# A change to a kernel

A Trainium2 kernel in Tile. Each change is traced through the code before it is run; then its result is given, and at the end why.

## The inputs

From the reference program:

~~~python
D_MODEL = 1024
BATCH = 1
SEQ = 512
DEPTH = 2
MEM_LEN = 256
BRANCH_WIDTH = D_MODEL // 2
N_BRANCH = 4
RWKV_HEAD_DIM = 64
RWKV_HEADS = BRANCH_WIDTH // RWKV_HEAD_DIM
RWKV_LORA = 64
RWKV_GN_EPS = 64e-5
MLA_NOPE = 64
MLA_ROPE = 32
MLA_V = 64
MLA_HEADS = BRANCH_WIDTH // MLA_V
MLA_Q_LORA = 3 * D_MODEL // 8
MLA_KV_LORA = D_MODEL // 4
ROPE_THETA = 10000.0
Q_BLOCK = 128
CONV_KERNEL = 31
XATTN_HEADS = 4
XATTN_HEAD_DIM = BRANCH_WIDTH // XATTN_HEADS
DEEPNORM_ALPHA = (2.0 * DEPTH) ** 0.25
DEEPNORM_BETA = (8.0 * DEPTH) ** -0.25
LN_EPS = 1e-5
RMS_EPS = 1e-6
MASK_VALUE = -1e30
RWKV_SHIFT_COLS = 3 * BRANCH_WIDTH + 2 * RWKV_LORA
SPLIT_SIZES = (
    RWKV_SHIFT_COLS, BRANCH_WIDTH,
    MLA_Q_LORA, MLA_KV_LORA, MLA_ROPE, BRANCH_WIDTH,
    2 * BRANCH_WIDTH, BRANCH_WIDTH,
    BRANCH_WIDTH, BRANCH_WIDTH,
    N_BRANCH * D_MODEL,
)
SPLIT_POINTS = tuple(int(s) for s in np.cumsum(SPLIT_SIZES)[:-1])
IN_COLS = int(sum(SPLIT_SIZES))
~~~

The reference program's inputs, by name, type and shape:

~~~text
x: float32 [1, 512, 1024]
mem: float32 [1, 256, 1024]
positions: int32 [1, 512]
w_in: float32 [2, 1024, 10016]
b_gate: float32 [2, 4, 1024]
rwkv_mu: float32 [2, 1664]
rwkv_w0: float32 [2, 512]
rwkv_w2: float32 [2, 64, 512]
rwkv_a0: float32 [2, 512]
rwkv_a2: float32 [2, 64, 512]
rwkv_k_k: float32 [2, 512]
rwkv_k_a: float32 [2, 512]
rwkv_r_k: float32 [2, 8, 64]
rwkv_lnx_g: float32 [2, 512]
rwkv_lnx_b: float32 [2, 512]
mla_q_norm: float32 [2, 384]
mla_w_uq: float32 [2, 384, 768]
mla_kv_norm: float32 [2, 256]
mla_w_ukv: float32 [2, 256, 1024]
conv_w: float32 [2, 31, 512]
conv_b: float32 [2, 512]
conv_ln_g: float32 [2, 512]
conv_ln_b: float32 [2, 512]
xattn_w_mem_kv: float32 [2, 1024, 1024]
w_o_branch: float32 [2, 4, 512, 1024]
w_out: float32 [2, 1024, 1024]
ln_g: float32 [2, 1024]
ln_b: float32 [2, 1024]
~~~

## The kernel

This version passes the check below. Parts that the changes do not touch are left out, as marked.

~~~python
import math
from contextlib import ExitStack
import numpy as np
import concourse.bass as bass
import concourse.tile as tile
from concourse import mybir
from concourse._compat import with_exitstack
F32 = mybir.dt.float32
F32R = mybir.dt.float32r
BF16 = mybir.dt.bfloat16
I32 = mybir.dt.int32
U8 = mybir.dt.uint8
# ... lines 13 to 15 left out
PSUM = bass.MemoryType.PSUM
DRAM = bass.MemoryType.DRAM
LAYERS = 2
SEQ = 512
# ... lines 20 to 25 stand in the diff
LN_EPS = 1e-5
RMS_EPS = 1e-6
# ... lines 28 to 39 left out
_CPARTS = [
    ("ident", 128), ("bones", 128), ("bones2", 2), ("reset", 256), ("invf", 16), ("rn", 8), ("mstr", 64),
# ... lines 42 to 47 left out
    NCST += _c
CH_P, CH_RG, CH_MG, CH_U, CH_CG, CH_XQ, CH_XG, CH_M = 0, 13, 17, 21, 29, 33, 37, 41
# ... lines 50 to 56 stand in the diff
        self.done = {}
        self.seen = {}
        self.slots = {}
    def start(self, eng, outs, ins):
        s = self.clk.get(eng, 0.0)
        for n in outs + ins:
            t, e = self.done.get(n, (0.0, eng))
            s = max(s, t if e == eng else t + self.LAT)
        return s
    def end(self, eng, t, outs, ins):
        for n in outs:
            self.done[n] = (t, eng)
        for n in outs + ins:
            self.seen[n] = max(t, self.seen.get(n, 0.0))
# ... lines 71 to 75 left out
    def dma(self, size, outs, ins):
        t = self.start("DMA", [n for n in outs if self.done.get(n, ("", ""))[1] != "DMA"], ins) + 1700.0 + size / 250.0
        self.end("DMA", t, outs, ins)
    def slot(self, key, bufs, name):
        q = self.slots.setdefault(key, [])
        q.append(name)
        if len(q) > bufs:
            self.done[name] = (self.seen.get(q.pop(0), 0.0), "")
    def spawn(self, gen, t=None):
        self.tasks.append([self.t if t is None else t, gen, None])
    def _step(self, task):
        self.t = task[0]
        try:
            cond = next(task[1])
# ... lines 90 to 93 left out
        task[2] = cond if callable(cond) else None
        if cond == "slack":
            task[2] = lambda: self.clk["DVE"] <= self.now()
    def run(self, stream):
        blocked, over = None, False
        while True:
            for task in self.tasks:
                if task[2] is not None and task[2]():
                    task[2] = None
                    task[0] = max(task[0], self.now())
            free = [x for x in self.tasks if x[2] is None]
            nxt = min(free, key=lambda x: x[0]) if free else None
            if blocked is not None and blocked():
                blocked = None
            idle = over or blocked is not None
            if nxt is not None and (idle or nxt[0] <= self.now()):
                self._step(nxt)
            elif not idle:
                self.t = self.now()
                try:
                    cond = next(stream)
                except StopIteration:
                    over = True
                    continue
                blocked = cond if callable(cond) else None
            elif over and not self.tasks:
                return
            else:
                ahead = max(self.clk.values())
                if self.now() >= ahead:
                    raise RuntimeError("nothing can go on")
                self.clk["PE"] = ahead
# ... lines 126 to 129 left out
class Engine:
    def __init__(self, plan, eng, key):
        self.plan, self.eng, self.key = plan, eng, key
    def __getattr__(self, name):
        f = getattr(self.eng, name)
        def call(*a, **k):
            o = k.get("out", a[0] if a else None)
            i = k.get("in_", k.get("in0", a[1] if len(a) > 1 else o))
            n = 1
            for d in (o if name in ("activation", "copy") or self.key == "POOL" else i).shape[1:]:
# ... lines 140 to 142 left out
            elif self.key == "POOL":
                c = 330 + 200 * n if k.get("op") == ALU.pow else 250 + 1.6 * n
# ... lines 145 to 148 left out
            else:
                c = 65 + 1.04 * n
# ... lines 151 to 161 stand in the diff
        return t
# ... lines 163 to 169 stand in the diff
        for d in rhs.shape[1:]:
            n *= d
        c = (1.667 if rhs.dtype == F32 else 0.4167) * n
# ... lines 173 to 182 stand in the diff
            n *= d
        plan.dma(n, _names(o), _names(i))
        nc.sync.dma_start(o, i)
    def pool(bufs, **k):
        return Space(plan, ctx.enter_context(tc.tile_pool(bufs=bufs, **k)), bufs)
    cp = pool(1, name="cp")
    xp = pool(8, name="xp")
    wp = pool(3, name="wp")
    up = ctx.enter_context(tc.tile_pool(name="up", bufs=U_SLOTS))
    sp = pool(2, name="sp")
    dp = ctx.enter_context(tc.tile_pool(name="dp", bufs=1, space=DRAM))
    pp = pool(2, name="pp", space=PSUM)
    pa = pool(2, name="pa", space=PSUM)
    pg = pool(2, name="pg", space=PSUM)
    pc = pool(1, name="pc", space=PSUM)
    py = pool(1, name="py", space=PSUM)
    def u(name, cols=512, dt=F32, p=128):
        return up.tile([p, cols], dt, tag="u", name=name)
    def st(name, cols, bufs=8, dt=F32):
        return sp.tile([128, cols], dt, tag=f"st{cols}", name=name, bufs=bufs)
# ... lines 203 to 208 left out
    ident, bones, bones2, reset = cc("ident"), cc("bones"), cc("bones2"), cc("reset")
# ... lines 210 to 224 left out
    def constants():
        DMA(cst, A["cst"])
        t = u("lvm32", 192, I32)
        DMA(t, A["lvm"])
        pi = cp.tile([128, 4], I32, tag="pos", name="pos")
        DMA(pi, A["pos"])
        def run():
            V.tensor_copy(lvm, t.rearrange("p (a b) -> p a b", a=3))
            V.tensor_copy(idb, ident)
            V.tensor_copy(causal, cc("causal"))
            yield
        plan.spawn(run(), plan.done[t.tensor.name][0])
        plan.spawn(rotary(pi), 30000.0)
    def params(l):
        prm = cp.tile([128, NP], F32, tag="prm", name=f"prm{l}")
        DMA(prm, A["prm"][l])
        hp = cp.tile([128, NP], F32, tag="hprm", name=f"hprm{l}")
        V.tensor_scalar(out=hp, in0=prm, scalar1=0.5, scalar2=None, op0=ALU.mult)
        om = cp.tile([128, 17], F32, tag="om", name=f"om{l}")
        V.tensor_scalar(out=om[:, 0:13], in0=prm[:, 0:13], scalar1=-1.0, scalar2=1.0, op0=ALU.mult, op1=ALU.add)
        ka = PCOL["k_a"]
        V.tensor_scalar(out=om[:, 13:17], in0=prm[:, ka:ka + 4], scalar1=-0.5, scalar2=1.0, op0=ALU.mult, op1=ALU.add)
# ... lines 247 to 249 left out
    def rotary(pi):
# ... lines 251 to 258 left out
        V.tensor_scalar(out=n, in0=ang, scalar1=1.0 / (2.0 * math.pi), scalar2=magic, op0=ALU.mult, op1=ALU.add)
        V.tensor_scalar(out=n, in0=n, scalar1=magic, scalar2=None, op0=ALU.subtract)
        rest = 2.0 * math.pi
        for p in (6.0, 0.28125, 15.0 / 8192.0, 27.0 / 2 ** 18, None):
            piece = rest if p is None else p
# ... lines 264 to 266 left out
        V.tensor_scalar(out=ang, in0=ang, scalar1=3.1415925, scalar2=-3.1415925, op0=ALU.min, op1=ALU.max)
        S.activation(sin.rearrange("p a b -> p (a b)"), ang, AF.Sin)
        V.scalar_tensor_tensor(out=n, in0=ang, scalar=-1.0, in1=ang, op0=ALU.mult, op1=ALU.max)
        V.tensor_scalar(out=n, in0=n, scalar1=-1.0, scalar2=math.pi / 2, op0=ALU.mult, op1=ALU.add)
        S.activation(cos.rearrange("p a b -> p (a b)"), n, AF.Sin)
# ... lines 272 to 285 stand in the diff
                h, lo = (pool(name + n, cols) for n in "hl")
# ... lines 287 to 295 stand in the diff
        MM(o, ll, rh, start=False, stop=last)
    def project(w, xs, name, cols=512):
        h, lo = w
        ps = pp.tile([128, cols], F32, tag="pp", name="ps_" + name)
        for k in range(8):
            c = slice(128 * k, 128 * k + 128)
# ... lines 302 to 307 stand in the diff
        if isinstance(scale, float):
            G.tensor_scalar(out=dst, in0=src, scalar1=scale, scalar2=eps, op0=ALU.mult, op1=ALU.add)
# ... lines 310 to 314 left out
    X = [None] * (LAYERS + 1)
    MEM = [None] * LAYERS
    TOK = [A["xtok"]] + [None] * LAYERS
    phase = [None]
    def open_phase(name):
        phase[0] = ExitStack()
        return Space(plan, phase[0].enter_context(tc.tile_pool(name=name, bufs=1, reuse_waits="tile")), 1)
    def close_phase():
        phase[0].close()
    def memory_items(l):
        ms = []
        res = {}
        def load(pool):
            for i in range(4):
                raw = u(f"mr{i}_{l}")
                DMA(raw, A["memT"][:, 512 * i:512 * i + 512])
                h, lo = (pool(f"mem{n}{i}_{l}") for n in "hl")
                split(h, lo, raw)
# ... lines 333 to 337 left out
        def keys(h):
            def run(get):
                ps = yield from project((yield from get()), ms, f"mk{h}_{l}", 256)
                S.copy(res["k"][h // 2][:, 256 * (h % 2):256 * (h % 2) + 256], ps)
                yield
            return run
        def vpart(b):
            def run(get):
                wb = [(yield from get()), (yield from get())]
                ps = pp.tile([128, 2, 256], F32, tag="pp", name=f"pmv{b}_{l}")
                for i in range(2):
                    for k in range(8):
                        h, lo = wb[k // 4]
                        c = slice(256 * (k % 4), 256 * (k % 4) + 256)
                        tk = slice(128 * i, 128 * i + 128)
                        mm3(ps[:, i, :], ms[k][0][:, tk], ms[k][1][:, tk], h[:, c], lo[:, c], k == 0, k == 7)
                        if k == 3:
                            yield
# ... lines 356 to 361 stand in the diff
        its = [([(A["w_mk"][l, h], 1024)], keys(h)) for h in range(4)]
        its += [([(A["w_mv"][l, b, kh], 1024) for kh in range(2)], vpart(b)) for b in range(2)]
        return load, its
    def layer_items(l):
        items = []
        L = {}
# ... lines 368 to 372 left out
        def item(blocks, run, ready=None):
            items.append((blocks, run, ready))
        def ch_item(i, name, after, ready=None):
            def run(get):
                ps = yield from project((yield from get()), X[l], name + t_)
                after(ps)
                yield
            item([(A["w_ch"][l, i], 1024)], run, ready)
        def begin(get):
            if l == 0:
                fs, xs = [u(f"x0{k}") for k in range(8)], []
                for k in range(8):
                    DMA(fs[k], A["xT"][:, k, :])
                def splits():
                    for k in range(8):
                        plan.t = max(plan.t, plan.done[fs[k].tensor.name][0])
# ... lines 389 to 393 left out
                    X[0] = xs
                plan.spawn(splits())
            yield lambda: X[l] is not None
# ... lines 397 to 400 left out
            def later():
                DMA(w2a2, A["w2a2"][l])
# ... lines 403 to 405 left out
            plan.spawn(later(), plan.now() + 200.0)
            L["lora"] = L["rp"].tile([128, 512], F32, tag="lora", name="lora" + t_)
        item([], begin)
# ... lines 409 to 415 left out
        ch_item(12, "wlal", wlal)
        def q3(ap, c=4):
            return ap.rearrange("p (c v) -> p c v", c=c)
        def rk2(tag, name, shape, bufs=2):
            return L["rp"].tile([128] + shape, F32, tag=tag, name=name, bufs=bufs)
        def shifted(dst, src, width):
            d = dst.rearrange("p (a b) w -> p a b w", b=2)
            for c2 in range(2):
                for h in range(2):
                    o, i = d[HALF[h], :, c2, :], src[HALF[c2], :, h * width:(h + 1) * width]
                    if c2 == h:
                        S.copy(o, i)
                    else:
# ... lines 429 to 435 stand in the diff
            un = 2 * j + hf
            cs = slice(256 * hf, 256 * hf + 256)
            rr, kr, vr = r[:, cs], k[:, cs], v[:, cs]
            jc = slice(128 * j, 128 * j + 128)
# ... lines 440 to 453 stand in the diff
            V.tensor_tensor_scan(out=cum, data0=reset, data1=th, initial=0.0, op0=ALU.mult, op1=ALU.add)
            kk, sq = rt("kk"), rt("sq")
            S.activation(sq, kr, AF.Square, scale=pr("k_k", j))
            S.activation(kk, kr, AF.Copy, scale=pr("k_k", j))
            yield
            D = dpads[un % 3]
# ... lines 460 to 466 stand in the diff
            bt, kt, w = rt("bt"), rt("kt", "cum"), rt("w")
            V.scalar_tensor_tensor(out=bt, in0=ta, scalar=1.0, in1=kk, op0=ALU.add, op1=ALU.mult)
            V.scalar_tensor_tensor(out=bt, in0=bt, scalar=0.5, in1=E, op0=ALU.mult, op1=ALU.mult)
            S.activation(w, ta, AF.Identity, scale=hp("k_a", j), bias=om[:, 13 + j:14 + j])
            yield
            AR = rk2("AR", "AR" + t, [4, 2, 64])
            V.scalar_tensor_tensor(out=AR[:, :, 0, :], in0=q3(kk), scalar=-1.0, in1=D[:, :, 0:64], op0=ALU.mult, op1=ALU.mult)
# ... lines 474 to 493 stand in the diff
                V.scalar_tensor_tensor(out=M[:, c, :], in0=g0[:, c, 0, :], scalar=rn[:, c:c + 1], in1=cc("mstr"), op0=ALU.mult, op1=ALU.mult)
            bm = cc("bm")
            Mc = rk2("Mc", "Mc" + t, [4, 16], 1)
            V.tensor_scalar(out=Mc, in0=M[:, :, 0:16], scalar1=bm[:, 0:1], scalar2=None, op0=ALU.mult)
            for b in range(1, 4):
                V.scalar_tensor_tensor(out=Mc, in0=M[:, :, 16 * b:16 * b + 16], scalar=bm[:, b:b + 1], in1=Mc, op0=ALU.mult, op1=ALU.add)
            d1, d2 = scr[un % 2]
            DMA(d1.rearrange("(c p t) -> p c t", c=4, t=16), Mc)
            W = L["rp"].tile([32, 16, 16], F32, tag="W", name="W" + t, bufs=2)
# ... lines 503 to 537 stand in the diff
            yield lambda: not L["sub"]
            L["sub"] = True
# ... lines 540 to 554 left out
            zc = rk2("zc", "zc" + t, [2, 4, 16], 1)
            DMA(zc.rearrange("p z c t -> p (z c) t"), d2.rearrange("(z c p t) -> p (z c) t", z=2, c=4, t=16))
            plan.t = max(plan.t, plan.done[zc.tensor.name][0])
            yield
            Z = rk2("Z", "Z" + t, [4, 64])
            T = rk2("T", "T" + t, [4, 64], 1)
            for i, dst in ((1, T), (0, Z)):
                V.tensor_tensor(out=dst.rearrange("p c (b t) -> p c b t", b=4),
# ... lines 563 to 597 stand in the diff
                last = hf == 1 and c == 3
                s0 = state[j]
# ... lines 600 to 608 left out
                for h in HALF:
                    MM(w3[h, 1, :], Z[h, c, :], R[h, :], start=True, stop=True)
# ... lines 611 to 635 left out
            L["chains"] += 1
            mean, var = st("gm" + t, 4), st("gv" + t, 4)
            V.tensor_reduce(out=mean, in_=yb, axis=AX.X, op=ALU.add)
            V.tensor_scalar(out=mean, in0=mean, scalar1=1.0 / 64, scalar2=None, op0=ALU.mult)
            yield
# ... lines 641 to 653 stand in the diff
            yv = L["yr"][j][:, cs].rearrange("p (a b w) -> p a b w", a=2, b=2)
            bv = bon.rearrange("p (a b w) -> p a b w", a=2, b=2)
            for c2 in range(2):
                for h in range(2):
# ... lines 658 to 663 stand in the diff
                close_phase()
                L["rwkv"] = True
        def rkv_items(j):
            rkv = {}
            def take(n, i):
                def after(ps):
                    d = u(f"{n}{j}" + t_)
                    mix(4 * i + j, ps, d)
                    rkv[n] = d
                    if n == "v":
                        L["yr"][j] = u(f"yr{j}" + t_)
                        def both():
                            for hf in range(2):
                                yield lambda: L["next"] == 2 * j + hf and not L["front"] and L["chains"] >= 2 * j + hf - 1
                                L["next"] += 1
                                L["front"] = True
                                plan.spawn(rwkv_unit(j, hf, rkv["r"], rkv["k"], rkv["v"]))
                        plan.spawn(both())
                return after
# ... lines 683 to 688 stand in the diff
            a = u(f"cacc{i}" + t_)
            V.tensor_scalar(out=a, in0=hpad[:, 0:512], scalar1=hp("conv_w", 31 * i), scalar2=pr("conv_b", i), op0=ALU.mult, op1=ALU.add)
            yield
            for k in range(1, 31):
                V.scalar_tensor_tensor(out=a, in0=hpad[:, k:k + 512], scalar=hp("conv_w", 31 * i + k), in1=a, op0=ALU.mult, op1=ALU.add)
                L["taps"][i] = k
# ... lines 695 to 697 left out
            if L["nacc"] == 4:
                yield from conv_norm()
# ... lines 700 to 726 left out
        def conv_items(i):
            d = {}
# ... lines 729 to 740 stand in the diff
            S.activation(P, ps, AF.Exp, bias=nm, accum_out=sm)
# ... lines 742 to 744 left out
        def xhead(h, q):
            yield lambda: MEM[l] is not None and (h == 0 or ymem[h - 1] is not None)
# ... lines 747 to 760 left out
            for mb in range(2):
# ... lines 762 to 766 left out
                S.copy(p, ps)
# ... lines 768 to 774 left out
            S.copy(y, ps)
            ymem[h] = y
        def xq(h):
            def after(ps):
                q = u(f"xq{h}s" + t_)
                S.activation(q, ps, AF.Copy, scale=XSCALE)
                plan.spawn(xhead(h, q))
            return after
        latq, latk, latT = [], [], []
        def m(name, cols, tag, bufs, p=128, dt=F32):
            return L["mp"].tile([p, cols], dt, tag=tag, name=name, bufs=bufs)
        def rope(x1, x2, shape, bc, name):
            ts = [L["mp"].tile([128] + shape, F32, tag=f"rope{len(shape)}_{i}", name=f"{name}{i}") for i in range(4)]
            for i, (x, f) in enumerate(((x1, cos), (x2, sin), (x1, sin), (x2, cos))):
                V.tensor_tensor(out=ts[i], in0=x, in1=bc(f), op=ALU.mult)
            V.tensor_tensor(out=x1, in0=ts[0], in1=ts[1], op=ALU.subtract)
            V.tensor_tensor(out=x2, in0=ts[2], in1=ts[3], op=ALU.add)
        def lat_item(nb):
            def run(get):
                if nb == 0:
                    yield lambda: "rwkv" in L
                    L["mp"] = open_phase(f"mp{l}")
                    for tb in range(4):
                        latq.append(m(f"latq{tb}" + t_, 384, "lq", 4))
                        latk.append(m(f"latk{tb}" + t_, 256, "latk", 4))
                    L["kpe"] = L["mp"].tile([128, 4, 32], F32, tag="kpe", name="kpe" + t_)
                wb = [(yield from get()), (yield from get())]
                for tb in range(4):
                    ps = pp.tile([128, 224], F32, tag="pp", name=f"pl{nb}{tb}" + t_)
                    for k in range(8):
                        h, lo = wb[k // 4]
                        c = slice(224 * (k % 4), 224 * (k % 4) + 224)
                        tk = slice(128 * tb, 128 * tb + 128)
                        mm3(ps, X[l][k][0][:, tk], X[l][k][1][:, tk], h[:, c], lo[:, c], k == 0, k == 7)
                        if k == 3:
                            yield
                    if nb == 0:
                        S.copy(latq[tb][:, 0:224], ps)
                    elif nb == 1:
                        S.copy(latq[tb][:, 224:384], ps[:, 0:160])
                        S.copy(latk[tb][:, 0:64], ps[:, 160:224])
# ... lines 816 to 823 stand in the diff
            ssl = st("ssl" + t_, 8)
            for tb in range(4):
                j1, j2 = u(f"jq{tb}" + t_, 384), u(f"jk{tb}" + t_, 256)
                S.activation(j1, latq[tb], AF.Square, accum_out=ssl[:, 2 * tb:2 * tb + 1])
                S.activation(j2, latk[tb], AF.Square, accum_out=ssl[:, 2 * tb + 1:2 * tb + 2])
                yield
            rsl = st("rsl" + t_, 8)
            rstd_of(rsl, ssl, cc("rn"), RMS_EPS)
            yield
            for tb in range(4):
                V.tensor_scalar(out=latq[tb], in0=latq[tb], scalar1=rsl[:, 2 * tb:2 * tb + 1], scalar2=None, op0=ALU.mult)
                V.tensor_scalar(out=latk[tb], in0=latk[tb], scalar1=rsl[:, 2 * tb + 1:2 * tb + 2], scalar2=None, op0=ALU.mult)
            for i in range(5):
                src, k = (latq, i) if i < 3 else (latk, i - 3)
                g = pr("q_norm", k) if i < 3 else pr("kv_norm", k)
                ps = pa.tile([128, 512], F32, tag="pa", name=f"lt{i}" + t_)
                for tb in range(4):
                    TR(ps[:, 128 * tb:128 * tb + 128], src[tb][:, 128 * k:128 * k + 128])
                yield
                h, lo = u(f"lth{i}" + t_, 512, F32R), u(f"ltl{i}" + t_, 512, F32R)
                S.activation(h, ps, AF.Copy, scale=g)
                V.scalar_tensor_tensor(out=lo, in0=ps, scalar=g, in1=h.bitcast(F32), op0=ALU.mult, op1=ALU.subtract)
                latT.append((h, lo))
            kpe = L["kpe"]
            rope(kpe[:, :, 0:16], kpe[:, :, 16:32], [4, 16], lambda f: f, "rk" + t_)
            yield
            for hh in range(4):
                yield from mla_pair(hh)
            close_phase()
            L["mla"] = True
        ymla = []
        def mla_pair(hh):
# ... lines 856 to 858 left out
            kt = L["mp"].tile([128, 4, 2, 96], F32, tag="kt", name=f"kt{hh}" + t_)
# ... lines 860 to 866 stand in the diff
                ps = pa.tile([128, 2, 192], F32, tag="pa", name=f"pq{hh}{tp}" + t_)
# ... lines 868 to 874 left out
            for tp in range(2):
# ... lines 876 to 882 left out
                S.copy(kt[:, 2 * tp:2 * tp + 2, :, 0:64], ps[:, :, 0:128].rearrange("p a (h d) -> p a h d", h=2))
                S.copy(vt[:, 256 * tp:256 * tp + 256].rearrange("p (a d) -> p a d", a=2), ps[:, :, 128:256])
            rope(qt[:, :, :, 64:80], qt[:, :, :, 80:96], [4, 2, 16],
                 lambda f: f.unsqueeze(2).to_broadcast([128, 4, 2, 16]), f"rq{hh}" + t_)
            V.tensor_copy(kt[:, :, :, 64:96], kpe.unsqueeze(2).to_broadcast([128, 4, 2, 32]))
            yield
            for h in range(2):
                T = []
                for src, n in ((qt, "q"), (kt, "k")):
                    ps = pa.tile([128, 512], F32, tag="pa", name=f"m{n}T{hh}{h}" + t_)
# ... lines 893 to 895 left out
                    d = m(f"{n}T{hh}{h}" + t_, 512, f"{n}T", 2, 96)
                    S.copy(d, ps[0:96])
                    T.append(d)
                yield
                qT, kT = T
# ... lines 901 to 913 left out
                for kb in range(4):
# ... lines 915 to 920 left out
                    S.copy(p, ps)
# ... lines 922 to 925 left out
                    MM(ps[HALF[h], 128 * kb:512], vt[:, 128 * kb + 64 * h:128 * kb + 64 * h + 64], PT[kb], start=kb == 0, stop=kb == 3)
                yield
                S.copy(yo[HALF[h]], ps[HALF[h]])
            ymla.append(yo)
        merged, mcount = [None] * 8, [0] * 4
        def gate_items(base, name, ready, ys, res, op):
            for i in range(4):
                def after(ps, i=i):
                    t = sp.tile([128, 512], F32, tag="tg", name=f"t{name}{i}" + t_)
# ... lines 935 to 946 left out
                    plan.spawn(fin())
                ch_item(base + i, f"{name}{i}", after, lambda i=i: ready(i))
        def merge_items(n, ys):
            for d2 in range(4):
                def run(get, d2=d2):
                    wo = None
                    mcount[n] += 1
                    for b in range(2):
                        d = 2 * d2 + b
                        ps = yield from project((yield from get()), X[l], f"m{n}{d}" + t_)
                        t = sp.tile([128, 512], F32, tag="tg", name=f"tm{n}{d}" + t_)
                        S.activation(t, ps, AF.Tanh, scale=0.5, bias=hp("b_gate", 8 * n + d))
                        yield
                        wh, wl = wo = wo or (yield from get())
                        ps = pp.tile([128, 512], F32, tag="pp", name=f"po{n}{d}" + t_)
                        for k in range(4):
                            c = slice(512 * b + 128 * k, 512 * b + 128 * k + 128)
                            mm3(ps, wh[:, c], wl[:, c], ys[k][0], ys[k][1], k == 0, k == 3)
                            if k == 1:
                                yield
                        if merged[d] is None:
                            mg = u(f"merged{d}" + t_)
                            merged[d] = mg
                            V.scalar_tensor_tensor(out=mg, in0=t, scalar=1.0, in1=ps, op0=ALU.add, op1=ALU.mult)
                        else:
# ... lines 972 to 977 stand in the diff
        def plain(i, y, g):
# ... lines 979 to 984 left out
        def end_items():
            E = {}
            def start(get):
# ... lines 988 to 995 left out
                def affine(ll):
                    res = []
                    for n in ("ln_g", "ln_b"):
                        for i in range(2):
                            b = ep.tile([128, 512], F32, tag=f"{n}{i}{ll}", name=f"{n}{i}_{ll}" + t_)
                            DMA(b, A[n][ll, 512 * i:512 * i + 512].unsqueeze(0).to_broadcast([128, 512]))
# ... lines 1002 to 1004 left out
                if l:
# ... lines 1006 to 1016 left out
                    plan.spawn(residual(), plan.done[ab[3].tensor.name][0])
                else:
# ... lines 1019 to 1025 left out
                    plan.spawn(residual(), plan.done[E["z"][3][1].tensor.name][0])
# ... lines 1027 to 1029 left out
                for d in range(8):
                    h, lo = u(f"mg{d}h" + t_, 512, F32R), u(f"mg{d}l" + t_, 512, F32R)
                    split(h, lo, merged[d])
                    E["m"].append((h, lo))
            item([], start)
            E["n"], E["bs"] = 0, []
            def out_item(cb):
                def run(get):
                    z = E["z"]
                    wb = [(yield from get()), (yield from get())]
                    for tb in range(4):
                        ps = pp.tile([128, 256], F32, tag="pp", name=f"pz{cb}{tb}" + t_)
                        for k in range(8):
                            h, lo = wb[k // 4]
                            c = slice(256 * (k % 4), 256 * (k % 4) + 256)
                            tk = slice(128 * tb, 128 * tb + 128)
                            mm3(ps, E["m"][k][0][:, tk], E["m"][k][1][:, tk], h[:, c], lo[:, c], k == 0, k == 7)
                            if k == 3:
                                yield
                        if E["y"][tb] <= cb // 2:
                            yield lambda: E["y"][tb] > cb // 2
                        zs = z[tb][cb // 2][:, 256 * (cb % 2):256 * (cb % 2) + 256]
                        V.tensor_tensor(out=zs, in0=zs, in1=ps, op=ALU.add)
                        if cb == 0:
                            E["bs"].append(st(f"lbs{tb}" + t_, 24))
# ... lines 1055 to 1060 stand in the diff
                out_item(cb)
            def norm(tb):
# ... lines 1063 to 1102 left out
            if l + 1 < LAYERS:
                load, its = memory_items(l + 1)
                def first(get):
                    load(lambda n: E["ep"].tile([128, 512], F32R, tag=n[:5], name=n))
                    yield
                item([], first)
                for b, r in its:
                    item(b, r)
                def close(get):
                    yield lambda: "done" in E
                    close_phase()
                    X[l + 1] = E["x"]
                item([], close)
        if l == 0:
            load, its = memory_items(0)
            def first(get):
                load(lambda n: u(n, 512, F32R))
                yield
        for j in range(4):
            rkv_items(j)
            if l == j == 0:
                item([], first, lambda: True)
        for nb in range(3):
            lat_item(nb)
        for i in range(4):
            conv_items(i)
        if l == 0:
            for b, r in its:
                item(b, r)
        for h in range(4):
            ch_item(CH_XQ + h, f"xq{h}", xq(h), lambda h=h: MEM[l] is not None and (h < 2 or ymem[h - 2] is not None))
        gate_items(CH_XG, "xg", lambda i: ymem[i] is not None, ymem, Y[3], plain)
# ... lines 1135 to 1137 left out
        gate_items(CH_RG, "rg", lambda i: "rwkv" in L and mcount[2] == 4, L["yr"], Y[0], bias)
# ... lines 1139 to 1143 left out
    def stream(items):
        items, todo, held, runs = list(items), [], [], []
        count, look = [0], [1]
        def pick():
            for n, (blocks, run, ready) in enumerate(items):
                if not blocks and ready is None:
                    return n if n == 0 else None
                if ready is None or ready():
# ... lines 1152 to 1158 stand in the diff
                        return
                    blocks, run, _ = items.pop(n)
                    todo.extend(blocks)
                    runs.append(run)
                    if not blocks:
                        continue
# ... lines 1165 to 1184 stand in the diff
def _pk(a):
    k, n = a.shape
    return a.reshape(k // 128, 128, n).transpose(1, 0, 2)
def _chan(a):
    return a.reshape(-1, 128).T
def _constants():
    c = {}
    r = np.arange(64)
    c["ident"] = np.eye(128, dtype=np.float32)
# ... lines 1194 to 1207 left out
    lvm = np.concatenate([two(low(16)), two(low(16).T), two(low(32).T)], 1).astype(np.int32)
    return cst, lvm
def layout(x, mem, positions, w_in, b_gate, rwkv_mu, rwkv_w0, rwkv_w2, rwkv_a0, rwkv_a2, rwkv_k_k, rwkv_k_a,
           rwkv_r_k, rwkv_lnx_g, rwkv_lnx_b, mla_q_norm, mla_w_uq, mla_kv_norm, mla_w_ukv, conv_w, conv_b,
           conv_ln_g, conv_ln_b, xattn_w_mem_kv, w_o_branch, w_out, ln_g, ln_b):
    L = LAYERS
    a = {}
    a["xT"] = _pk(x[0].T)
    a["xtok"] = x[0].reshape(4, 128, DM).transpose(1, 0, 2)
    a["memT"] = _pk(mem[0].T).reshape(128, 2048)
    a["pos"] = positions[0].reshape(4, 128).T
# ... lines 1219 to 1224 left out
    def tiles(w, cols, kk):
        k, n = w.shape
        t = w.reshape(k // (128 * kk), kk, 128, n // cols, cols)
        return t.transpose(3, 0, 2, 1, 4).reshape(n // cols, k // (128 * kk), 128, kk * cols)
    a["w_ch"] = np.stack([tiles(chm[l], 128, 8)[:, 0] for l in range(L)])
    a["w_lat"] = np.stack([tiles(lat[l], 224, 4).reshape(6, 128, 896) for l in range(L)])
# ... lines 1231 to 1239 left out
    prm = []
    for l in range(L):
        p = {
# ... lines 1243 to 1247 left out
            "conv_w": conv_w[l].T.reshape(4, 128, 31).transpose(1, 0, 2).reshape(128, 124),
            "ln_g": _chan(ln_g[l]), "ln_b": _chan(ln_b[l]),
        }
        prm.append(np.concatenate([p[n] for n, _ in _PARTS], 1))
# ... lines 1252 to 1254 left out
def kernel(**inputs):
    import concourse.bacc as _bacc
    from concourse.bass_utils import run_bass_kernel_spmd as _run
    arrays = layout(**{n: np.asarray(v) for n, v in inputs.items()})
    nc = _bacc.Bacc("TRN2", target_bir_lowering=False, num_devices=1)
    aps = {n: nc.dram_tensor(f"in_{n}_dram", a.shape, mybir.dt.from_np(a.dtype), kind="ExternalInput").ap()
# ... lines 1261 to 1266 left out
~~~

## The check

Each version is built for the chip and then run in the instruction-level simulator with its race detector on. The run must end, and the outputs must be finite and agree with the reference within bounds. A version can fail by a data race, a semaphore race, a deadlock, NaN or inf, wrong values, a read of memory that it has not written, or a refusal by the build. The simulator fills memory that was never written with NaN and refuses most reads of bytes that still belong to an earlier tile. Tile gives a tile its slot at its first write; tiles of one tag take their slots in the order in which the code first writes them, while other ready work may be reordered; a deadlock over slots is found when the kernel is built.

## Change 1, to the kernel above

~~~diff
--- before.py
+++ after.py
@@ -20,6 +20,8 @@
 DM = 1024
 U_SLOTS = 31
 LOOK = 2
+WR = 2
+WH = 3
 ALPHA = (2.0 * LAYERS) ** 0.25
 KAPPA = 0.5 * math.exp(-0.5)
 GN_EPS = 64e-5
@@ -50,7 +52,8 @@
 N_CH = 73
 class Plan:
     LAT = 130.0
-    def __init__(self):
+    def __init__(self, keep):
+        self.keep = keep
         self.clk = {"PE": 0.0, "ACT": 0.0, "DVE": 0.0, "POOL": 0.0}
         self.t = 0.0
         self.tasks = []
@@ -151,11 +154,18 @@
             args = list(a) + list(k.values())
             outs = _names(o, k.get("accum_out"))
             self.plan.op(self.key, c, outs, [x for x in _names(*args) if x not in outs])
-            return f(*a, **k)
+            return self.plan.keep(f(*a, **k))
         return call
 class Space:
     def __init__(self, plan, pool, bufs):
-        self.plan, self.pool, self.bufs = plan, pool, bufs
+        self.plan, self.pool, self.bufs, self.live = plan, pool, bufs, 0
+    def take(self, shape, name, n=1):
+        while self.live > self.bufs - n:
+            yield lambda: self.live <= self.bufs - n
+        self.live += n
+        return [self.tile(shape, F32, "ps", name + "x" * i) for i in range(n)]
+    def free(self, n=1):
+        self.live -= n
     def tile(self, shape, dt, tag, name, bufs=None):
         t = self.pool.tile(shape, dt, tag=tag, name=name, **({} if bufs is None else {"bufs": bufs}))
         self.plan.slot((id(self.pool), tag), bufs or self.bufs, t.tensor.name)
@@ -163,7 +173,7 @@
 @with_exitstack
 def trunk_kernel(ctx: ExitStack, tc: tile.TileContext, A, out, dbg=None):
     nc = tc.nc
-    plan = Plan()
+    plan = Plan(tc.keep_in_program_order)
     V, S, G = Engine(plan, nc.vector, "DVE"), Engine(plan, nc.scalar, "ACT"), Engine(plan, nc.gpsimd, "POOL")
     def MM(o, lhsT, rhs, start, stop):
         n = 1
@@ -173,10 +183,10 @@
         if rhs.dtype == F32 and lhsT.shape[-1] == 64:
             c = max(75.0, c * (0.6 if lhsT.shape[0] == 64 else 0.54))
         plan.op("PE", c, _names(o), _names(lhsT, rhs))
-        nc.tensor.matmul(o, lhsT, rhs, start=start, stop=stop)
+        plan.keep(nc.tensor.matmul(o, lhsT, rhs, start=start, stop=stop))
     def TR(o, i):
         plan.op("PE", 110.0, _names(o), _names(i))
-        nc.tensor.transpose(o, i, ident)
+        plan.keep(nc.tensor.transpose(o, i, ident))
     def DMA(o, i):
         n = 512
         for d in o.shape[1:]:
@@ -272,14 +282,18 @@
     def split(dst_h, dst_l, src):
         S.copy(dst_h, src)
         V.tensor_tensor(out=dst_l, in0=src, in1=dst_h.bitcast(F32), op=ALU.subtract)
+    wlive = {"raw": 0, "hl": 0}
     def weights(src, cols, name, pool=None):
-        raw = wp.tile([128, cols], F32, tag="wr", name=name, bufs=2)
+        wlive["raw"] += 1
+        raw = wp.tile([128, cols], F32, tag="wr", name=name, bufs=WR)
         w = []
         cuts = [slice(0, cols)] if name != "w0" else [slice(256 * i, 256 * i + 256) for i in range(4)]
         for c in cuts:
             DMA(raw[:, c], src[:, c])
         def run():
             if pool is None:
+                yield lambda: wlive["hl"] < WH
+                wlive["hl"] += 1
                 h = wp.tile([128, cols], F32R, tag="wh", name=name + "h")
                 lo = wp.tile([128, cols], F32R, tag="wl", name=name + "l")
             else:
@@ -287,9 +301,12 @@
             for c in cuts:
                 split(h[:, c], lo[:, c], raw[:, c])
                 yield
+            wlive["raw"] -= 1
             w.extend((h, lo))
         plan.spawn(run(), plan.done[raw.tensor.name][0])
         return w
+    def free(n=1):
+        wlive["hl"] -= n
     def mm3(o, lh, ll, rh, rl, first, last):
         MM(o, lh, rl, start=first, stop=False)
         MM(o, lh, rh, start=False, stop=False)
@@ -302,6 +319,7 @@
             mm3(ps, h[:, c], lo[:, c], xs[k][0], xs[k][1], k == 0, k == 7)
             if k % 2 and k < 7:
                 yield
+        free()
         return ps
     def rstd_of(dst, src, scale, eps):
         n = src.shape[-1]
@@ -356,6 +374,7 @@
                     yield
                 for i in range(2):
                     S.copy(res["v"][i][:, 256 * b:256 * b + 256], ps[:, i, :])
+                free(2)
                 if b == 1:
                     MEM[l] = (res["k"], res["v"])
             return run
@@ -429,7 +448,7 @@
                         V.tensor_copy(o, i)
         state = [None] * 4
         L["yr"] = [None] * 4
-        L["units"] = L["chains"] = L["next"] = L["read"] = 0
+        L["units"] = L["chains"] = L["next"] = L["read"] = L["read_y"] = 0
         L["sub"] = L["front"] = False
         def rwkv_unit(j, hf, r, k, v):
             t = f"_{l}_{j}_{hf}"
@@ -440,14 +459,14 @@
             w2a2, lora, om = L["w2a2"], L["lora"], L["om"]
             def rt(name, tag=None):
                 return rk2(tag or name, name + t, [256], 1)
-            zw = pg.tile([128, 256], F32, tag="pg", name="zw" + t)
+            zw, za = yield from pg.take([128, 256], "zw" + t, 2)
             MM(zw, w2a2[0:64, jc], lora[0:64, cs], start=True, stop=True)
-            za = pg.tile([128, 256], F32, tag="pg", name="za" + t)
             MM(za, w2a2[64:128, jc], lora[64:128, cs], start=True, stop=True)
             yield
             th, ta = rt("th"), rt("ta")
             S.activation(th, zw, AF.Tanh, scale=0.5, bias=hp("w0", j))
             S.activation(ta, za, AF.Tanh, scale=0.5, bias=hp("a0", j))
+            pg.free(2)
             V.tensor_scalar(out=th, in0=th, scalar1=1.0, scalar2=KAPPA, op0=ALU.add, op1=ALU.mult)
             yield
             cum = rt("cum")
@@ -460,7 +479,7 @@
             S.activation(D[:, :, 1:65], q3(cum), AF.Exp, scale=-1.0)
             E = rt("E", "th")
             S.activation(E, cum, AF.Exp)
-            ss = pg.tile([128, 2, 2], F32, tag="pg", name="ss" + t)
+            ss, = yield from pg.take([128, 2, 2], "ss" + t)
             for c in range(2):
                 MM(ss[:, c, :], sq[:, 128 * c:128 * c + 128], bones2, start=True, stop=True)
             yield
@@ -474,20 +493,21 @@
             V.tensor_tensor(out=AR[:, :, 1, :], in0=q3(rr), in1=D[:, :, 1:65], op=ALU.mult)
             yield
             def gram(src, n):
-                ps = pg.tile([128, 4, 2, 64], F32, tag="pg", name=n + t)
+                ps, = yield from pg.take([128, 4, 2, 64], n + t)
                 for c in range(4):
                     for h in HALF:
                         MM(ps[h, c, :, :], src[h, 64 * c:64 * c + 64], AR[h, c, :, :], start=True, stop=True)
                 return ps
-            g0 = gram(bt, "g0")
             s1 = st("s1" + t, 4)
             V.tensor_scalar(out=s1.rearrange("p (a b) -> p a b", a=2), in0=ss, scalar1=1e-24, scalar2=None, op0=ALU.max)
+            pg.free()
             V.reciprocal(s1, s1)
             rn = rk2("rn", "rn" + t, [4])
             rnv, s1v = rn.rearrange("p (a b) -> p a b", b=2), s1.rearrange("p (a h) -> p a h", h=2)
             for c2 in range(2):
                 for h in range(2):
                     V.tensor_copy(rnv[HALF[h], :, c2], s1v[HALF[c2], :, h])
+            g0 = yield from gram(bt, "g0")
             yield
             M = rk2("M", "M" + t, [4, 64])
             for c in range(4):
@@ -503,35 +523,40 @@
             DMA(W.rearrange("p a b -> p (a b)"), d1.rearrange("(q e) -> q e", q=32))
             P = rk2("P", "P" + t, [4, 64])
             V.tensor_tensor(out=P, in0=g0[:, :, 1, :], in1=cc("minc").unsqueeze(1).to_broadcast([128, 4, 64]), op=ALU.mult)
+            pg.free()
             V.tensor_tensor(out=w, in0=w, in1=kr, op=ALU.mult)
             yield
             V.tensor_tensor(out=kt, in0=w, in1=E, op=ALU.mult)
-            g1 = gram(kt, "g1")
+            g1 = yield from gram(kt, "g1")
             rb = rt("rb", "sq")
             V.scalar_tensor_tensor(out=rb, in0=rr, scalar=pr("r_k", j), in1=w, op0=ALU.mult, op1=ALU.mult)
             yield
             NQ = rk2("NQ", "NQ" + t, [4, 2, 64])
             mask = cst[:, CCOL["mstr"][0]:CCOL["minc"][1]].rearrange("p (a b) -> p a b", a=2)
             V.tensor_tensor(out=NQ, in0=g1, in1=mask.unsqueeze(1).to_broadcast([128, 4, 2, 64]), op=ALU.mult)
-            bo = pg.tile([128, 256], F32, tag="pg", name="bo" + t)
+            pg.free()
+            bo, = yield from pg.take([128, 256], "bo" + t)
             MM(bo, bones, rb, start=True, stop=True)
             yield
             bon = rk2("bon", "bon" + t, [256], 3)
             V.tensor_tensor(out=bon, in0=bo, in1=vr, op=ALU.mult)
+            pg.free()
             bk = rk2("bk", "bk" + t, [2, 4, 64])
             vt = rk2("vt", "vt" + t, [4, 64])
-            ps = pg.tile([128, 2, 2, 128], F32, tag="pg", name="tb" + t)
+            ps, = yield from pg.take([128, 2, 2, 128], "tb" + t)
             for x, src in enumerate((bt, kt)):
                 for c in range(2):
                     TR(ps[:, x, c, :], src[:, 128 * c:128 * c + 128])
             yield
             shifted(bk.rearrange("p x c w -> p (x c) w"), ps.rearrange("p x c w -> p (x c) w"), 64)
-            yield
-            ps = pg.tile([128, 2, 128], F32, tag="pg", name="tv" + t)
+            pg.free()
+            yield
+            ps, = yield from pg.take([128, 2, 128], "tv" + t)
             for c in range(2):
                 TR(ps[:, c, :], vr[:, 128 * c:128 * c + 128])
             yield
             shifted(vt, ps, 64)
+            pg.free()
             L["read"] += hf
             L["front"] = False
             plan.t = max(plan.t, plan.done[W.tensor.name][0])
@@ -563,35 +588,37 @@
                                 in0=zc[:, i].unsqueeze(2).to_broadcast([128, 4, 4, 16]),
                                 in1=bm.unsqueeze(1).unsqueeze(3).to_broadcast([128, 4, 4, 16]), op=ALU.mult)
             yield
-            def each(name, lhs, rhs):
-                ps = pg.tile([128, 4, 64], F32, tag="pg", name=name + t)
+            def each(ps, lhs, rhs):
                 for c in range(4):
                     for h in HALF:
                         MM(ps[h, c, :], lhs[h, c, :], rhs[h, c, :], start=True, stop=True)
-                return ps
             def lv(i):
                 return lvm[:, i, :].unsqueeze(1).to_broadcast([128, 4, 64])
-            ps = each("x0", M, T)
-            yield
-            Xs = rk2("X", "X0" + t, [4, 64], 1)
-            S.copy(Xs, ps)
-            yield
-            dT = each("dt", Z, Xs)
-            dz = each("dz0", Xs, Z)
-            yield
-            V.copy_predicated(T, lv(0), dT)
-            V.copy_predicated(Z, lv(1), dz)
-            yield
-            ps = each("x1", M, T)
-            yield
-            Xs = rk2("X", "X1" + t, [4, 64], 1)
-            S.copy(Xs, ps)
-            yield
-            dz = each("dz1", Xs, Z)
-            yield
-            V.copy_predicated(Z, lv(2), dz)
+            for i in range(2):
+                ps, = yield from pg.take([128, 4, 64], f"x{i}" + t)
+                each(ps, M, T)
+                yield
+                Xs = rk2("X", f"X{i}" + t, [4, 64], 1)
+                S.copy(Xs, ps)
+                pg.free()
+                yield
+                if i == 0:
+                    dT, dz = yield from pg.take([128, 4, 64], f"dt{i}" + t, 2)
+                    each(dT, Z, Xs)
+                    each(dz, Xs, Z)
+                    yield
+                    V.copy_predicated(T, lv(0), dT)
+                    V.copy_predicated(Z, lv(1), dz)
+                    pg.free(2)
+                else:
+                    dz, = yield from pg.take([128, 4, 64], f"dz{i}" + t)
+                    each(dz, Xs, Z)
+                    yield
+                    V.copy_predicated(Z, lv(2), dz)
+                    pg.free()
+                yield
             L["sub"] = False
-            yield lambda: L["chains"] == un
+            yield lambda: L["chains"] == un and L["read_y"] == un
             yb = py.tile([128, 4, 64], F32, tag="py", name="yb" + t)
             for c in range(4):
                 first = hf == 0 and c == 0
@@ -641,13 +668,14 @@
             yc, ys = rt("yc"), rt("ys")
             V.tensor_tensor(out=q3(yc), in0=yb, in1=mean.unsqueeze(2).to_broadcast([128, 4, 64]), op=ALU.subtract)
             S.activation(ys, yc, AF.Square)
+            L["read_y"] += 1
             yield
             V.tensor_reduce(out=var, in_=q3(ys), axis=AX.X, op=ALU.add)
             rs = st("gr" + t, 4)
             rstd_of(rs, var, 1.0 / 64, GN_EPS)
             yield
             V.tensor_tensor(out=q3(yc), in0=q3(yc), in1=rs.unsqueeze(2).to_broadcast([128, 4, 64]), op=ALU.mult)
-            ps = pg.tile([128, 2, 128], F32, tag="pg", name="ty" + t)
+            ps, = yield from pg.take([128, 2, 128], "ty" + t)
             for c in range(2):
                 TR(ps[:, c, :], yc[:, 128 * c:128 * c + 128])
             yield
@@ -658,6 +686,8 @@
                     V.scalar_tensor_tensor(
                         out=yv[HALF[h], :, c2, :], in0=ps[HALF[c2], :, 64 * h:64 * h + 64],
                         scalar=pr("lnx_g", j)[HALF[h]], in1=bv[HALF[h], :, c2, :], op0=ALU.mult, op1=ALU.add)
+                if c2 == 1:
+                    pg.free()
                 yield
             L["units"] += 1
             if L["units"] == 8:
@@ -683,6 +713,7 @@
             for i, n in enumerate("rkv"):
                 ch_item(4 * i + j, f"{n}{j}", take(n, i), lambda: L["read"] >= j)
         cacc = [None] * 4
+        L["vals"] = L["glus"] = 0
         L["nacc"], L["taps"] = 0, [0] * 4
         yconv = []
         def taps(i, hpad):
@@ -729,12 +760,14 @@
             def glu(ps):
                 d["t"] = sp.tile([128, 512], F32, tag="tg", name=f"tglu{i}" + t_)
                 S.activation(d["t"], ps, AF.Tanh, scale=0.5)
+                L["glus"] += 1
             def val(ps):
                 hpad = hpads[i % 2]
                 V.scalar_tensor_tensor(out=hpad[:, 30:542], in0=d["t"], scalar=1.0, in1=ps, op0=ALU.add, op1=ALU.mult)
                 plan.spawn(taps(i, hpad))
-            ch_item(CH_U + 4 + i, f"glu{i}", glu, lambda: i < 2 or L["taps"][i - 2] >= 20)
-            ch_item(CH_U + i, f"val{i}", val, lambda: i < 2 or L["taps"][i - 2] == 30)
+                L["vals"] += 1
+            ch_item(CH_U + 4 + i, f"glu{i}", glu, lambda: L["vals"] == i and (i < 2 or L["taps"][i - 2] >= 20))
+            ch_item(CH_U + i, f"val{i}", val, lambda: L["glus"] > i and (i < 2 or L["taps"][i - 2] == 30))
         def normalise(P, ps, tag):
             nm, sm = st("nm" + tag, 1), st("sm" + tag, 1)
             V.tensor_reduce(out=nm, in_=ps, axis=AX.X, op=ALU.max, negate=True)
@@ -816,8 +849,10 @@
                     else:
                         S.copy(latk[tb][:, 64:256], ps[:, 0:192])
                         S.copy(L["kpe"][:, tb, :], ps[:, 192:224])
-                    if nb == 2 and tb == 3:
-                        plan.spawn(latents())
+                    if tb == 3:
+                        free(2)
+                        if nb == 2:
+                            plan.spawn(latents())
                     yield
             item([(A["w_lat"][l, 2 * nb + kh], 896) for kh in range(2)], run, lambda: "rwkv" in L)
         def latents():
@@ -860,7 +895,10 @@
             vt = m(f"mv{hh}" + t_, 512, "mv", 2)
             def lq(name, cols):
                 return m(name, cols, "lq", 4, 128, F32R)
+            yield lambda: wlive["raw"] < WR
             wq = weights(A["w_uq"][l, hh], 576, f"uq{hh}" + t_, lq)
+            while wlive["raw"] == WR:
+                yield lambda: wlive["raw"] < WR
             wk = weights(A["w_ukv"][l, hh], 512, f"ukv{hh}" + t_, lq)
             yield lambda: wq and wk
             for tp in range(2):
@@ -972,6 +1010,7 @@
                             mt = sp.tile([128, 512], F32, tag="mt", name=f"mt{n}{d}" + t_)
                             V.scalar_tensor_tensor(out=mt, in0=t, scalar=1.0, in1=ps, op0=ALU.add, op1=ALU.mult)
                             V.tensor_tensor(out=merged[d], in0=merged[d], in1=mt, op=ALU.add)
+                        free(b)
                         yield
                 blocks = [(A["w_ch"][l, CH_M + 8 * n + 2 * d2], 1024), (A["w_o"][l, n, d2], 1024), (A["w_ch"][l, CH_M + 8 * n + 2 * d2 + 1], 1024)]
                 item(blocks, run, lambda: all(y is not None for y in ys))
@@ -1055,6 +1094,8 @@
                         V.bn_stats(E["bs"][tb][:, 6 * cb:6 * cb + 6], zs)
                         if cb == 3:
                             plan.spawn(norm(tb))
+                        if tb == 3:
+                            free(2)
                         yield
                 item([(A["w_out"][l, 2 * cb + kh], 1024) for kh in range(2)], run)
             for cb in range(4):
@@ -1152,7 +1193,7 @@
                     return n
             return None
         def prefetch():
-            while len(held) < look[0]:
+            while len(held) < look[0] and wlive["raw"] < WR:
                 if not todo:
                     n = pick()
                     if n is None:
@@ -1165,20 +1206,23 @@
                 held.append(weights(*todo.pop(0), f"w{count[0]}"))
                 count[0] += 1
         def get():
-            if not held:
+            while not held:
                 prefetch()
+                if not held:
+                    yield lambda: wlive["raw"] < WR
+            if not held[0]:
+                yield lambda: held[0]
             w = held.pop(0)
             prefetch()
-            if not w:
-                yield lambda: w
             return w
         while items or runs:
             prefetch()
             if not runs:
                 yield lambda: pick() is not None
                 continue
-            run = runs[0]
-            yield from run(get)
+            for cond in runs[0](get):
+                prefetch()
+                yield cond
             runs.pop(0)
             look[0] = LOOK
     plan.run(stream([it for l in range(LAYERS) for it in layer_items(l)]))
~~~

### Trace

1. Hunks in order.
 - WR=2 and WH=3 name the slot counts of `wr` and of `wh`/`wl` (pool wp, bufs=3).
 - Plan, Engine, MM and TR pass each compute instruction to `tc.keep_in_program_order`. DMAs are not passed.
 - Space gains `take`/`free`, with the single tag "ps".
 - `weights` counts `raw` and `hl`. `free` is called in project, vpart, lat, merge and out_item.
 - rwkv_unit takes its pg banks with `take`, g0 moves below the rn copies, and the level solve becomes a loop.
 - `read_y` gates yb. glu and val gain `vals`/`glus`. mla_pair waits on `raw`.
 - prefetch stops at raw == WR, get waits in a loop, and stream calls prefetch at every yield.

2. What keeping the order means. Before, ready work could pass a stalled instruction. Now, if an ACT copy needs a slot whose last reader is a PE matmul, and that matmul needs an ACT copy emitted later, neither can start. The Trainium skill's PSUM page says the ScalarE and VectorE queues are strict FIFO and matmuls start in program order. Each slot writer must therefore be emitted after the old tile's last reader, or at least have no such cycle.

3. pg: can three banks be live? `take` loops on `self.live > self.bufs - n`, with bufs 2. For n=2 it goes on only at live 0, for n=1 at live ≤ 1. It rechecks after every wake-up and adds to live with no yield between test and increment. zw/za: 0→2, both Tanh reads, then free(2). ss: +1, and the max into s1 reads it before free. g0: freed after M and P have read it. g1: freed after NQ. bo: freed after bon. tb and tv: freed after `shifted`. No unit asks for a bank while holding one, so no hold-and-wait exists. The loop pairs x0 (free), dT/dz (free 2), x1 (free), dz1 (free). ty is freed at c2 == 1, after both c2 rounds have read it. pg closes.

4. Does the moved g0 lose data? ss is read into s1 before its free, and g0 is first read by the M loop after `yield from gram(bt, "g0")`. bt and AR are already written. T and Z in the loop keep the old order: both X0 products, both predicated copies, then x1 from M and T. Operands are unchanged. Closed.

5. yb: py has one buffer. The old unit's reads of yb are the mean reduce and the subtract into yc; `L["read_y"] += 1` follows the subtract. The next unit waits for `L["read_y"] == un`, so its first matmul is emitted after those reads. Counts 0..7 match the unit number. Closed.

6. hl balance. project: +1/-1. vpart: two gets, free(2) after the copies. lat and out_item: free(2) at tb == 3, after the last matmul. merge: the gate weights are freed by project, and wo by `free(b)`, 0 then 1. All balanced; the mla weights use their own pool and are not counted.

7. Is the limit WH held at every moment? The code is `yield lambda: wlive["hl"] < WH`, then `wlive["hl"] += 1`, with no recheck, unlike `take`. In Plan.run every blocked task's condition is tested at the top of a trip, and only one task is stepped per trip. Let conversion tasks C and D both be due (times ≤ now) with hl = 2. Trip a steps C, which yields its lambda. Trip b finds it true, clears it and sets C's time to now; D has the smaller time and is stepped. Trip c finds D's lambda true, since hl is still 2, and clears it. The same trip c then steps C: hl=3. When D is stepped, hl=4. Nothing refuses it, so a fourth wh/wl pair goes into three slots.

8. Can hl be 2 with C and D both pending? In lat, `wb = [(yield from get()), (yield from get())]` pops A and B, both live, so hl=2. Each pop is followed by prefetch, and look is 2, so C and D are loaded as raw. Their times are the raw slots' last use plus about 130 + 1700 + 512*896/250 = 3665 ns. Those last uses are the subtracts of A and B, at least 65 + 1.04*896 = 997 ns apart on DVE. One stream step in lat is 12 matmuls of 0.4167*224 = 93 ns, 1120 ns. Both times can fall inside one step, and now() also jumps by `self.clk["PE"] = ahead`. out_item and vpart have the same form, with steps of 1280 ns against about 1130 ns. The coincidence is possible in many places, certain in none from the printed lines, since op() and now() are partly left out.

9. What would follow. D's `S.copy(h, ...)` is put on ACT needing the slot of A. A is read by matmuls k<4 of tb = 0..3. pp has two banks, so tb=2 needs the `S.copy(latq[0]...)` of tb=0. About 3.7 us after the pops the stream is near tb=1, so some evacuations come after D's copy on ACT. ACT waits for PE at tb=3, and PE waits for an ACT copy behind it: a cycle over slots.

10. raw: in mla_pair the first `yield lambda: wlive["raw"] < WR` is not rechecked, while the second is a `while`. stream's prefetch can fill raw between wake-up and step. A third wr tile then makes a DMA wait for a split; the DMA is not on a kept compute queue and the split usually goes on. Weaker than step 9.

11. tag "tg", two buffers. glu(i) keeps t until val(i). The new terms stop glu(i+1) before val(i), so conv alone holds one. But glu is allowed at 20 taps and val at 30, and `pick` may take later items between. Gate or merge tiles there would have only the other slot, since the waiting t keeps its own until val. The later items first in the list are memory keys and xq, which take no tg, so this needs an unlucky order.

12. pa and the 31-slot u pool get no counter, though their writers are now in order too. xhead and mla_pair each hold one pa tile at a time as far as printed, two in all; the middle parts are left out. u lifetimes cannot be formed from the printed lines.

13. Values: no arithmetic changes and no new unwritten reads appear; synchronisation stays with the framework, so races are unlikely. The remaining risk is a cycle over slots that the build would find, first at the unrechecked hl gate and then at the ungated pools. The gates elsewhere are careful, so a pass remains quite possible; the forecast leans slightly to a deadlock.

Verdict before the run: it deadlocks (chance of passing: 49 in 100).

### Result

The version deadlocked.

~~~text
DeadlockException: Deadlock detected!
Tile prm1_8953 (needed by I-8954, InstDMACopy from kernel.py::195) is waiting for a slot of tag 'prm' of pool 'cp' (bufs=1); all of that tag's slots are held by prm0_176.
Tile w54h_4885 (needed by I-4887, InstTensorCopy from kernel.py::157) is waiting for a slot of tag 'wh' of pool 'wp' (bufs=3); all of that tag's slots are held by w51h_4786, w52h_4821, w53h_4881.
Tile w56_4987 (needed by I-4988, InstDMACopy from kernel.py::195) is waiting for a slot of tag 'wr' of pool 'wp' (bufs=2); all of that tag's slots are held by w54_4866, w55_4985.
Tile pl02_0_4933 (needed by I-4934, InstMatmult from kernel.py::186) is waiting for a slot of tag 'pp' of pool 'pp' (bufs=2); all of that tag's slots are held by pl00_0_4868, pl01_0_4907.
If the tiles on a line above must be live at the same time, raise bufs= for their tag or give some of them another tag.
  line 1307, in kernel: with tile.TileContext(nc) as tc:
~~~

## Why change 1 failed

Another version passed the same check. Against the failing version:

~~~diff
--- before.py
+++ after.py
@@ -292,7 +292,8 @@
             DMA(raw[:, c], src[:, c])
         def run():
             if pool is None:
-                yield lambda: wlive["hl"] < WH
+                while wlive["hl"] == WH:
+                    yield lambda: wlive["hl"] < WH
                 wlive["hl"] += 1
                 h = wp.tile([128, cols], F32R, tag="wh", name=name + "h")
                 lo = wp.tile([128, cols], F32R, tag="wl", name=name + "l")
@@ -397,6 +398,7 @@
                 after(ps)
                 yield
             item([(A["w_ch"][l, i], 1024)], run, ready)
+        mcount = [0] * 4
         def begin(get):
             if l == 0:
                 fs, xs = [u(f"x0{k}") for k in range(8)], []
@@ -854,7 +856,7 @@
                         if nb == 2:
                             plan.spawn(latents())
                     yield
-            item([(A["w_lat"][l, 2 * nb + kh], 896) for kh in range(2)], run, lambda: "rwkv" in L)
+            item([(A["w_lat"][l, 2 * nb + kh], 896) for kh in range(2)], run, lambda: "rwkv" in L and mcount[2] >= 3)
         def latents():
             ssl = st("ssl" + t_, 8)
             for tb in range(4):
@@ -895,7 +897,8 @@
             vt = m(f"mv{hh}" + t_, 512, "mv", 2)
             def lq(name, cols):
                 return m(name, cols, "lq", 4, 128, F32R)
-            yield lambda: wlive["raw"] < WR
+            while wlive["raw"] == WR:
+                yield lambda: wlive["raw"] < WR
             wq = weights(A["w_uq"][l, hh], 576, f"uq{hh}" + t_, lq)
             while wlive["raw"] == WR:
                 yield lambda: wlive["raw"] < WR
@@ -965,7 +968,7 @@
                 yield
                 S.copy(yo[HALF[h]], ps[HALF[h]])
             ymla.append(yo)
-        merged, mcount = [None] * 8, [0] * 4
+        merged = [None] * 8
         def gate_items(base, name, ready, ys, res, op):
             for i in range(4):
                 def after(ps, i=i):
@@ -1218,7 +1221,7 @@
         while items or runs:
             prefetch()
             if not runs:
-                yield lambda: pick() is not None
+                yield lambda: wlive["raw"] < WR and pick() is not None
                 continue
             for cond in runs[0](get):
                 prefetch()
~~~

The fault is the unrechecked gate in `weights`: `yield lambda: wlive["hl"] < WH`, then `wlive["hl"] += 1`. The item with nb = 0 holds w51 and w52, both converted before its first matmul, so hl is 2. Tile pl00_0 is 4868; twelve matmuls (k = 0 to 3) take the ids up to the yield, and w53h_4881 and w54h_4885 follow at once. No `free` comes between them, so w54's task must have passed the test before w53's task added; hl became 3, then 4, with three wh slots.

The copy I-4887 into w54h therefore stands on ACT before the `S.copy(latq[tb][:, 0:224], ps)` of tb = 0. It waits for w51h, which the matmuls up to tb = 3 still read. pl02_0 waits for a pp slot, held by pl00_0 and pl01_0, whose evacuation copies stand behind I-4887. PE and ACT wait on each other. The lines for w56 and prm1 are likely consequences: w54's raw slot waits for the split that cannot run.

The deciding rule comes from the code and the message: with `keep_in_program_order`, a writer that finds all of its tag's slots held must not precede, on its own engine, an instruction that the last readers of those tiles need. `while wlive["hl"] == WH:` around the yield retests before the increment, with no yield between. It cures this over-admission. The passing version also holds the lat items until `mcount[2] >= 3` and changes two raw waits; whether the retest alone would pass is not shown.

On a chip. The build stops while the instructions are being ordered, so no program exists and nothing reaches a chip.

The trace in hindsight. Steps 7 to 9 decided it: two tasks woken at hl = 2, a fourth pair, and a cycle through ACT, PE and pp. Step 8 is confirmed for lat. One statement of step 9 is false. Step 9: "About 3.7 us after the pops the stream is near tb=1". The copy I-4887 comes in tb = 0, after its twelfth matmul and before pl01_0_4907; the 3665 ns count from the raw slots' last use, not from the pops. So every evacuation follows that copy, not "some". Step 10's unrechecked raw test is a second weakness, not shown as the cause; the passing version does not have it. Step 8 left the clock open because op() and now() are partly left out; steps 11 and 12 remain guesses.

To carry over. When a change fixes the issue order and guards slots with a counter, run two waiting tasks through one wake-up: if the condition is not tested again directly before the increment, both pass, and the extra slot writer can block its own engine queue.
